# A change to a kernel

A Trainium2 kernel in Tile. Each change is traced through the code before it is run; then its result is given, and at the end why.

## The inputs

From the reference program:

~~~python
D_MODEL = 1024
BATCH = 1
SEQ = 1024
DEPTH = 1
DEC_BATCH = 1
DEC_SEQ = 512
PAST_LEN = 128
D_RNN = D_MODEL
RG_BLOCKS = 16
RG_BW = D_RNN // RG_BLOCKS
RG_C = 8.0
CONV_W = 4
CONV_LEFT = 2
HEAD_DIM = 64
HEADS_PER_GROUP = 8
ATT_GROUPS = ((128, 1), (512, 4), (2048, 16))
N_GROUPS = len(ATT_GROUPS)
ATT_W = N_GROUPS * HEADS_PER_GROUP * HEAD_DIM
ATT_OUT = HEADS_PER_GROUP * HEAD_DIM
ATT_BLOCK = 64
ROT_DIM = HEAD_DIM // 4
ROPE_THETA = 500000.0
D_FF = ((-(-8 * D_MODEL // 3) + 255) // 256) * 256
N_MOD = 6
EPS = 1e-6
NEG_INF = -1e30
IN_SPLITS = (D_RNN, 2 * D_RNN, 2 * D_RNN + ATT_W, 2 * D_RNN + 2 * ATT_W, 2 * D_RNN + 3 * ATT_W)
IN_COLS = 2 * D_RNN + 3 * ATT_W + 2 * D_MODEL
kernel_name = 'griffin_dilated_window_adaln_encoder'
_drawn_inputs = setup_inputs
def setup_inputs(seed: int = 0) -> dict:
    key = jax.random.key(seed)
    ks = jax.random.split(key, 24)
    def nrm(k, shape, s):
        return jax.random.normal(k, shape, jnp.float32) * s
    a0 = jax.random.uniform(ks[15], (DEPTH, 2, D_RNN), jnp.float32, minval=0.9, maxval=0.999)
    return {
        'x_prompt': nrm(ks[0], (BATCH, SEQ, D_MODEL), 1.0),
        'x_sample': nrm(ks[1], (DEC_BATCH, DEC_SEQ, D_MODEL), 1.0),
        'c_prompt': nrm(ks[2], (BATCH, D_MODEL), 1.0),
        'c_sample': nrm(ks[3], (DEC_BATCH, D_MODEL), 1.0),
        'w_ada': nrm(ks[4], (DEPTH, D_MODEL, N_MOD * D_MODEL), 0.5 * D_MODEL ** -0.5),
        'b_ada': nrm(ks[5], (DEPTH, N_MOD * D_MODEL), 0.01),
        'norm1_g': 1.0 + nrm(ks[6], (DEPTH, D_MODEL), 0.02),
        'w_in': nrm(ks[7], (DEPTH, D_MODEL, IN_COLS), D_MODEL ** -0.5),
        'conv_w': nrm(ks[8], (DEPTH, CONV_W, D_RNN), CONV_W ** -0.5),
        'conv_b': nrm(ks[9], (DEPTH, D_RNN), 0.01),
        'rg_wa': nrm(ks[10], (DEPTH, 2, RG_BLOCKS, RG_BW, RG_BW), RG_BW ** -0.5),
        'rg_ba': nrm(ks[11], (DEPTH, 2, RG_BLOCKS, RG_BW), 0.01),
        'rg_wx': nrm(ks[12], (DEPTH, 2, RG_BLOCKS, RG_BW, RG_BW), RG_BW ** -0.5),
        'rg_bx': nrm(ks[13], (DEPTH, 2, RG_BLOCKS, RG_BW), 0.01),
        'rg_lambda': jnp.log(a0) - jnp.log1p(-a0),
        'w_br_rnn': nrm(ks[16], (DEPTH, D_RNN, D_MODEL), D_RNN ** -0.5),
        'w_br_attn': nrm(ks[17], (DEPTH, ATT_OUT, D_MODEL), ATT_OUT ** -0.5),
        'w_out': nrm(ks[18], (DEPTH, D_MODEL, D_MODEL), D_MODEL ** -0.5),
        'norm2_g': 1.0 + nrm(ks[19], (DEPTH, D_MODEL), 0.02),
        'w_ffn_in': nrm(ks[20], (DEPTH, D_MODEL, 2 * D_FF), D_MODEL ** -0.5),
        'w_ffn_out': nrm(ks[21], (DEPTH, D_FF, D_MODEL), D_FF ** -0.5),
        'final_g': 1.0 + nrm(ks[22], (D_MODEL,), 0.02),
    }
def setup_inputs(seed=0):
    import zlib
    import numpy as np
    out = dict(_drawn_inputs(seed))
    spreads = {}
    factors = {'b_ada': 4.696,
     'norm1_g': 8.0,
     'conv_b': 8.0,
     'rg_ba': 41.61,
     'rg_bx': 37.085,
     'norm2_g': 8.0,
     'final_g': 8.057}
    for name, (base, spread) in spreads.items():
        noise = np.random.default_rng([zlib.crc32(name.encode()), seed]).standard_normal(out[name].shape)
        drawn = base * np.exp(spread * noise) if base else spread * noise
        out[name] = __import__('jax').numpy.asarray(drawn.astype(out[name].dtype))
    for name, factor in factors.items():
        out[name] = (out[name] * factor).astype(out[name].dtype)
    return out
~~~

## The kernel

This version passes the check below. Parts that the changes do not touch are left out, as marked.

~~~python
from collections import deque
from contextlib import ExitStack
import numpy as np
import concourse.bass as bass
import concourse.tile as tile
from concourse import mybir
from concourse._compat import with_exitstack
F32 = mybir.dt.float32
F32R = mybir.dt.float32r
BF16 = mybir.dt.bfloat16
AF = mybir.ActivationFunctionType
ALU = mybir.AluOpType
PSUM = bass.MemoryType.PSUM
P = 128
D = 1024
KD = 8
SEQS = ((0, 1024), (1024, 512))
T = 1536
NCH = 3
CH = 512
NT = 12
NFF = 22
# ... lines 23 to 30 stand in the diff
    blocks, tiles = [], []
    if g == 2:
        for i in range(NT):
            blocks.append((P * i, P))
            tiles.append((P * i, P, 256 if i < 8 else 384, [(i, 0, P)]))
        return blocks, tiles
    for base, n in SEQS:
        L = n // d
        for r in range(d):
            b = base + r * L
            if L == P:
                blocks.append((b, P))
                tiles.append((b, P, 64, [(len(blocks) - 1, 0, P)]))
# ... lines 44 to 46 left out
            for a, e in zip(edges[:-1], edges[1:]):
                blocks.append((b + a, e - a))
            for i in range(L // P):
                lo, hi = max(0, P * i - 64), min(L, P * i + 192)
                use = []
                for m in (first + i, first + i + 1):
                    o, w = blocks[m]
                    use.append((m, o - b - lo, w))
                tiles.append((b + lo, hi - lo, 64 if i == 0 else 0, use))
    return blocks, tiles
@with_exitstack
def encoder_kernel(
    ctx: ExitStack, tc: tile.TileContext,
    x, cT, c, w_ada1, w_ada2, b_ada1, vecs, final_g, w_in, w_bra, w_brb, w_out, w_fi, w_fo, gw,
    rope, mask, ident, y_prompt, y_sample, dbg=None, manual=True,
):
    nc = tc.nc
    v, s, g_, pe, sp = nc.vector, nc.scalar, nc.gpsimd, nc.tensor, nc.sync
    def dram(name, shape):
# ... lines 66 to 72 stand in the diff
    x1d = dram("x1d", [T, D])
    ffd = dram("ffd", [NFF, P, T])
    gtd = dram("gtd", [2, 2, D])
    if manual:
        ctx.enter_context(tc.manual_schedule())
    const = ctx.enter_context(tc.tile_pool(name="const", bufs=1))
    act1 = ctx.enter_context(tc.tile_pool(name="act1", bufs=6))
    wts = ctx.enter_context(tc.tile_pool(name="wts", bufs=2))
    tmp = ctx.enter_context(tc.tile_pool(name="tmp", bufs=2))
    psm = ctx.enter_context(tc.tile_pool(name="psm", bufs=4, space=PSUM))
    pss = ctx.enter_context(tc.tile_pool(name="pss", bufs=4, space=PSUM))
    def mmb():
        return psm.tile([P, CH], F32, tag="mm", name="mm")
    def sdb():
        return pss.tile([P, CH], F32, tag="sd", name="sd")
    idt = const.tile([P, P], F32, name="idt")
    vec = const.tile([P, 144], F32, name="vec")
    AB = const.tile([P, 4, 2, KD], F32, name="AB")
    mod = const.tile([P, 4, 2, KD], F32, name="mod")
    st = const.tile([P, 64], F32, name="st")
    side = deque()
    debt = [0.0]
    def drive(gen, rate=1.0):
        for _ in gen:
            debt[0] += rate
            while debt[0] >= 1.0:
                debt[0] -= 1.0
                if side:
                    side.popleft()()
    def drain():
        while side:
            side.popleft()()
    class Stream:
        def __init__(self, srcs, pool=wts, shape=(P, KD, P), raw="raw", hi="hi", lo="lo", rb=None):
            self.srcs, self.pool, self.shape = srcs, pool, list(shape)
            self.tags, self.rb = (raw, hi, lo), rb
            self.raws, self.parts = {}, {}
            self.nl = self.ns = 0
        def load(self, n):
            while self.nl < min(n, len(self.srcs)):
                t = self.pool.tile(self.shape, F32, tag=self.tags[0], bufs=self.rb, name="wraw")
                sp.dma_start(out=t, in_=self.srcs[self.nl])
# ... lines 115 to 120 stand in the diff
                lo = self.pool.tile(self.shape, F32R, tag=self.tags[2], name="wlo")
                split(t, hi, lo)
                self.parts[self.ns] = (hi, lo)
                self.ns += 1
        def get(self, i):
            self.load(i + 1)
            self.split(i + 1)
            return self.parts.pop(i)
        def ahead(self, i):
            self.load(i + 2)
            self.split(i + 2)
            self.load(i + 3)
    def split(t, hi, lo):
        s.copy(out=hi, in_=t)
        v.tensor_tensor(out=lo, in0=t, in1=hi.bitcast(F32), op=ALU.subtract)
    def mm3(ps, w, xs, nk, k0=0, first=True, last=True):
        hi, lo = w
        xh, xl = xs
        for k in range(k0, nk):
            a = first and k == 0
            z = last and k == nk - 1
# ... lines 142 to 149 left out
        v.reciprocal(out=dst, in_=b)
# ... lines 151 to 154 left out
    sp.dma_start(out=vec, in_=vecs)
    sp.dma_start(out=idt, in_=ident)
# ... lines 157 to 168 left out
    zs = Stream([w_in[i].rearrange("p (k m) -> p k m", k=KD) for i in zorder])
    p0s = ctx.enter_context(ExitStack())
    p0 = p0s.enter_context(tc.tile_pool(name="p0", bufs=1))
# ... lines 172 to 175 left out
    sp.dma_start(out=ct, in_=cT)
    sp.dma_start(out=cb, in_=c.partition_broadcast(P))
# ... lines 178 to 182 left out
        sp.dma_start(out=a, in_=x[t * P:(t + 1) * P, :])
# ... lines 184 to 223 left out
    def h_tiles():
        h.append(tuple(act1.tile([P, KD, CH], F32R, tag="a", name=nm) for nm in ("hh", "hl")))
    def h_tr(cc, k):
        ps = sdb()
# ... lines 228 to 230 left out
    def h_ev(cc, k, ps):
        hh, hl = h[cc]
        q = 0 if cc < 2 else 1
        tt = p0.tile([P, CH], F32, tag="ht", bufs=3, name="ht")
# ... lines 235 to 239 left out
    sp.dma_start(out=b1, in_=b_ada1)
# ... lines 241 to 272 left out
    def zgroup(w, cc, xs=None, nk=KD):
        hh, hl = xs if xs is not None else h[cc]
        hi, lo = w
        ps = mmb()
        W = (lambda k: hi[:, k], lambda k: lo[:, k])
        X = (lambda k: hh[:, k], lambda k: hl[:, k])
        half = nk // 2
        mm3(ps, W, X, half, last=False)
        yield None
        mm3(ps, W, X, nk, k0=half, first=False)
        yield ps
    zi = [0]
# ... lines 285 to 288 left out
        for cc in range(NCH):
# ... lines 290 to 308 left out
        for cc in range(1, NCH):
# ... lines 310 to 318 left out
    def mg_evac(i):
        def f(ps, cc):
            t = tmp.tile([P, CH], F32, tag="t2", name="gs")
            s.activation(out=t, in_=ps, func=AF.Sigmoid)
            g_.dma_start(out=gated[i, :, cc * CH:(cc + 1) * CH], in_=t)
        return f
# ... lines 325 to 331 left out
    with ExitStack() as sc:
        pr = sc.enter_context(tc.tile_pool(name="pr", bufs=1))
# ... lines 334 to 342 left out
        v.reciprocal(out=tb, in_=tb)
# ... lines 344 to 358 left out
            def f(ps, cc):
                o = 2 + cc * CH if cc < 2 else 1028
                s.copy(out=xp[:, o:o + CH], in_=ps)
            return f
        def gr_evac(gg):
            def f(ps, cc):
                s.copy(out=gg[:, cc * CH:(cc + 1) * CH], in_=ps)
# ... lines 366 to 369 left out
        for i in range(1):
            gparts.append([pr.tile([P, 4, P], F32R, name=f"g{nm}{i}") for nm in ("hi", "lo")])
# ... lines 372 to 381 left out
        def rnn_side(j, xp, gwp):
# ... lines 383 to 397 left out
            def gate(cc, dd):
                def f():
                    hi, lo = gwp
                    cols = slice(cc * CH, (cc + 1) * CH)
                    for a, nm in enumerate((f"r{dd}", f"i{dd}")):
                        q = 2 * dd + a
                        ps = sdb()
                        pe.matmul(ps, lhsT=hi[:, q], rhs=R["xh"][:, cols], start=True, stop=False)
                        pe.matmul(ps, lhsT=hi[:, q], rhs=R["xl"][:, cols], start=False, stop=False)
                        pe.matmul(ps, lhsT=lo[:, q], rhs=R["xh"][:, cols], start=False, stop=True)
                        s.activation(out=R[nm][:, cols], in_=ps, func=AF.Sigmoid,
                                     bias=vec[:, 56 + 8 * q + j:57 + 8 * q + j])
                return f
            def decay(dd):
                def f():
                    r, i = R[f"r{dd}"], R[f"i{dd}"]
                    a0 = R[f"a{dd}"] = big("a0")
                    s.activation(out=a0, in_=r, func=AF.Exp, scale=kk[:, 1, dd, j:j + 1])
                    s.activation(out=r, in_=r, func=AF.Tanh, scale=kk[:, 2, dd, j:j + 1])
                    g_.tensor_tensor(out=i, in0=i, in1=R["xc"], op=ALU.mult)
                    v.scalar_tensor_tensor(out=r, in0=a0, scalar=1.0, in1=r, op0=ALU.add, op1=ALU.mult)
                    v.tensor_scalar(out=a0, in0=r, scalar1=-1.0, scalar2=1.0, op0=ALU.mult, op1=ALU.add)
                    v.scalar_tensor_tensor(out=r, in0=a0, scalar=1.0, in1=r, op0=ALU.add, op1=ALU.mult)
# ... lines 421 to 425 left out
                def f():
                    r, i, a0 = R[f"r{dd}"], R[f"i{dd}"], R[f"a{dd}"]
                    v.tensor_tensor(out=i, in0=i, in1=r, op=ALU.mult)
                    for b0, n in SEQS:
                        a_, u_, o_ = a0[:, b0:b0 + n], i[:, b0:b0 + n], r[:, b0:b0 + n]
                        if dd:
                            a_, u_, o_ = a_[:, ::-1], u_[:, ::-1], o_[:, ::-1]
                        v.tensor_tensor_scan(out=o_, data0=a_, data1=u_, initial=0.0, op0=ALU.mult, op1=ALU.add)
# ... lines 434 to 473 left out
        drain()
    with ExitStack() as sc:
        pa = sc.enter_context(tc.tile_pool(name="pa", bufs=2))
        rp = pa.tile([P, 2, T], F32, name="rp", bufs=1)
        mk = pa.tile([P, 512], F32, name="mk", bufs=1)
        sp.dma_start(out=rp, in_=rope)
        sp.dma_start(out=mk, in_=mask)
        def fold(dst, cc, d):
            if cc < 2:
                n = CH // d
                return dst[:, 0:1024].rearrange("p (r l) -> p l r", r=d)[:, cc * n:(cc + 1) * n, :]
            return dst[:, 1024:T].rearrange("p (r l) -> p l r", r=d)
        def unf(t, d):
            return t.rearrange("p (l r) -> p l r", r=d)
        def rope_evac(dst, d, scale):
            def f(ps, cc):
                t1 = pa.tile([P, CH], F32, tag="t1", name="t1")
                sh = pa.tile([P, CH], F32, tag="sh", name="sh")
                cols = slice(cc * CH, (cc + 1) * CH)
                v.scalar_tensor_tensor(out=t1, in0=ps, scalar=scale, in1=rp[:, 0, cols], op0=ALU.mult, op1=ALU.mult)
                v.stream_shuffle(sh, ps, SHUF)
                v.scalar_tensor_tensor(out=sh, in0=sh, scalar=scale, in1=rp[:, 1, cols], op0=ALU.mult, op1=ALU.mult)
                v.tensor_tensor(out=fold(dst, cc, d), in0=unf(t1, d), in1=unf(sh, d), op=ALU.add)
            return f
        def v_evac(dst, d):
# ... lines 499 to 505 stand in the diff
            nfull = sum(1 for b in blocks if b[1] == P)
            pos = {b: n for n, b in enumerate(order)}
            vt = pa.tile([P, 16, P], F32, tag="vt", name="vt")
            def vts(lo, hi):
                def f():
                    ps = sdb()
                    n0 = order[lo]
                    w = blocks[n0][1]
                    for n in range(lo, hi):
                        o, w = blocks[order[n]]
                        pe.transpose(ps[:w, (n - lo) * P:(n - lo + 1) * P], vf[:, o:o + w], idt)
                    s.copy(out=vt[:w, lo:hi, :], in_=ps[:w, :(hi - lo) * P].rearrange("p (n m) -> p n m", m=P))
                return f
            slots = []
            for a, b in ((0, nfull), (nfull, len(order))):
                for lo in range(a, b, 4):
                    slots.append([vts(lo, min(lo + 4, b))])
            S = {}
            def stA(i):
                def f():
# ... lines 526 to 532 stand in the diff
                    for e in range(2):
                        r = slice(64 * e, 64 * e + 64)
                        pe.matmul(ps[e][:, :n], lhsT=qf[r, P * i:P * i + P], rhs=kf[r, ks:ks + n],
                                  start=True, stop=True)
# ... lines 537 to 546 stand in the diff
                def f():
                    use = tiles[i][3]
                    sm, ot = S[i]
                    ps = sdb().rearrange("p (b e m) -> p b e m", b=2, e=2)
                    pt = pa.tile([P, 2, 2, P], F32, tag="pt", name="pt")
                    for b, (m, o, w) in enumerate(use):
                        for e in range(2):
                            pe.transpose(ps[:w, b, e, :], sm[:, e, o:o + w], idt)
                    if len(use) == 2 and use[0][2] == use[1][2]:
                        v.tensor_copy(out=pt, in_=ps)
                    else:
                        for b, (m, o, w) in enumerate(use):
                            v.tensor_copy(out=pt[:w, b], in_=ps[:w, b])
                    S[i] = pt, ot
                return f
            def stC(i):
                def f():
                    use = tiles[i][3]
                    pt, ot = S.pop(i)
                    tt = i % 4
                    if tt == 0:
                        S["o"] = sdb()
                    ps = S["o"]
                    for e in range(2):
                        for b, (m, o, w) in enumerate(use):
                            pe.matmul(ps[:, tt * P + 64 * e:tt * P + 64 * e + 64], lhsT=pt[:w, b, e, :],
# ... lines 573 to 581 stand in the diff
                fs = []
                if 0 <= i - 2:
                    fs.append(stC(i - 2))
                if 0 <= i - 1 < NT:
                    fs.append(stB(i - 1))
                if i < NT:
                    fs.append(stA(i))
                slots.append(fs)
# ... lines 590 to 595 stand in the diff
                vf = pa.tile([P, T], F32, tag="vf", bufs=1, name="vf")
# ... lines 597 to 603 stand in the diff
    a2 = ctx.enter_context(ExitStack())
    act2 = a2.enter_context(tc.tile_pool(name="act2", bufs=4))
    def big2(nm, shape, dt=F32R):
        return act2.tile(shape, dt, tag="b", name=nm)
    att = []
    rnn = []
    def ada_slots(sl, first, last):
        def start():
            sp.dma_start(out=sl[:, 0:2, :], in_=c.partition_broadcast(P))
            s.activation(out=sl[:, 0:2, :], in_=sl[:, 0:2, :], func=AF.Silu)
            load(8 * first)
            load(8 * first + 1)
        def load(n):
            sp.dma_start(out=sl[:, 2 + n % 2, :], in_=w_ada2[8 + n])
        def ttr(n, q):
            def f():
                jk = tmp.tile([P, D], BF16, tag="t2", name="jk")
                v.tensor_tensor_reduce(out=jk, in0=sl[:, 2 + n % 2, :], in1=sl[:, q, :], scale=1.0, scalar=0.0,
                                       op0=ALU.mult, op1=ALU.add, accum_out=mod[:, n // 8, q, n % 8:n % 8 + 1])
                if q and n + 2 < 8 * last:
                    load(n + 2)
            return f
        def bias():
            bb = vec[:, 112:144].rearrange("p (a k) -> p a k", k=KD)
            for q in range(2):
                v.tensor_tensor(out=mod[:, first:last, q], in0=mod[:, first:last, q], in1=bb[:, first:last], op=ALU.add)
        return [start] + [ttr(n, q) for n in range(8 * first, 8 * last) for q in range(2)] + [bias]
    def gate_rows(i, m):
        ps = sdb()
        pe.transpose(ps[:16, :P], mod[:, m].rearrange("p a k -> p (a k)"), idt)
        gt = tmp.tile([16, P], F32, tag="t2", name="gt")
        s.copy(out=gt, in_=ps[:16, :P])
        g_.dma_start(out=gtd[i].rearrange("q (k p) -> (q k) p", p=P), in_=gt)
    def ada_second():
        def done():
            g2 = vec[:, 8:16].unsqueeze(1).to_broadcast([P, 2, KD])
            v.scalar_tensor_tensor(out=AB[:, 2], in0=mod[:, 2], scalar=1.0, in1=g2, op0=ALU.add, op1=ALU.mult)
            v.tensor_copy(out=AB[:, 3], in_=mod[:, 1])
# ... lines 642 to 689 stand in the diff
                cc = t // 4
                if t % 4 == 0:
                    att.append(big2("att", [P, 2, 4, CH]))
                ps = sdb()
                for j in range(4):
                    pe.transpose(ps[:, j * P:(j + 1) * P], a[:, j, :], idt)
                cols = slice((t % 4) * P, (t % 4 + 1) * P)
                ps3 = ps.rearrange("p (j m) -> p j m", j=4)
# ... lines 698 to 705 stand in the diff
                        tr(i - 2)
                    if i < NT:
                        work(i)
                        if i + 2 < NT:
                            load(i + 2)
                side.append(f)
# ... lines 712 to 717 stand in the diff
            rnn.append((rh, rl))
            def f(k):
                a = wts.tile([P, 2, CH], F32, tag="raw", name="rraw")
                sp.dma_start(out=a, in_=rnnd[k:k + 2, :, cc * CH:(cc + 1) * CH].rearrange("k p n -> p k n"))
# ... lines 722 to 741 stand in the diff
        glist = [(j + e, cc) for j in range(0, KD, 2) for cc in range(NCH) for e in range(2)]
        def gload(n):
            if n < KD * NCH:
                j, cc = glist[n]
# ... lines 746 to 756 stand in the diff
                if ps is not None:
                    v.tensor_tensor(out=gr, in0=ps, in1=gr, op=ALU.mult)
                yield
            for ps in zgroup(wb, cc, (att[cc][:, 0], att[cc][:, 1]), 4):
                if ps is not None:
                    v.tensor_tensor(out=ga, in0=ps, in1=ga, op=ALU.mult)
                    t = tmp.tile([P, CH], F32, tag="t2", name="mo")
# ... lines 764 to 786 stand in the diff
                if cc == 0:
                    ww[j] = was.get(j), wbs.get(j)
                if n == len(glist) - 3:
                    while side:
                        side.popleft()()
                if cc == 2 and j % 2 == 0:
                    was.load(j + 4)
                    wbs.load(j + 3)
                yield from mgroup(*ww[j], j, cc)
                gload(n + 2)
                if cc == 2:
                    was.split(j + 3)
# ... lines 799 to 804 stand in the diff
        drive(merge(), 0.7)
# ... lines 806 to 812 stand in the diff
        gt1 = {}
        def wo_tile(t):
            q = 0 if t < 8 else 1
            if q not in gt1:
                gt1[q] = pw.tile([P, D], F32, tag="gt", name="gt1")
                sp.dma_start(out=gt1[q], in_=gtd[0, q:q + 1, :].partition_broadcast(P).rearrange("p a d -> p (a d)"))
            xin = pw.tile([P, D], F32, tag="xin", bufs=2, name="xin")
            sp.dma_start(out=xin, in_=x[t * P:(t + 1) * P, :])
            mh, ml = ms.get(t)
            pp = [mmb(), mmb()]
            for k in range(KD):
                wh, wl_ = wo[k // 4]
                kk_ = k % 4
                for (lt, w) in ((mh, wh), (mh, wl_), (ml, wh)):
                    for e in range(2):
                        pe.matmul(pp[e], lhsT=lt[:, k], rhs=w[:, kk_, e * CH:(e + 1) * CH],
                                  start=(k == 0 and lt is mh and w is wh), stop=(k == KD - 1 and lt is ml))
                if k == 1:
                    ms.ahead(t)
                if k == KD - 1:
# ... lines 833 to 841 left out
            xs = pw.tile([P, D], F32, tag="xs", name="xs")
            rstd(st[:, 48:49], st[:, 2 * t:2 * t + 1], 1)
            v.tensor_scalar(out=xs, in0=xin, scalar1=st[:, 48:49], scalar2=None, op0=ALU.mult)
            def f():
                cc = t // 4
                if t % 4 == 0:
                    h2tiles(cc)
                cols = slice((t % 4) * P, (t % 4 + 1) * P)
                for b in range(2):
                    ps = sdb()
                    tt = tmp.tile([P, 4, P], F32, tag="t2", name="tt")
                    for n in range(4):
                        k = 4 * b + n
                        pe.transpose(ps[:, n * P:(n + 1) * P], xs[:, k * P:(k + 1) * P], idt)
                    for n in range(4):
                        k = 4 * b + n
                        s.activation(out=tt[:, n], in_=ps[:, n * P:(n + 1) * P], func=AF.Identity,
                                     scale=AB[:, 2, q, k:k + 1], bias=AB[:, 3, q, k:k + 1])
                    hi = h2[cc][0][:, 4 * b:4 * b + 4, cols]
                    v.tensor_copy(out=hi, in_=tt)
                    v.tensor_tensor(out=h2[cc][1][:, 4 * b:4 * b + 4, cols], in0=tt, in1=hi.bitcast(F32),
                                    op=ALU.subtract)
# ... lines 864 to 876 left out
    with ExitStack() as sc:
        pf = sc.enter_context(tc.tile_pool(name="pf", bufs=1))
        sg = {}
        def fg_evac(ps, cc):
            sg[cc] = pf.tile([P, CH], F32, tag="sg", bufs=4, name="sg")
# ... lines 882 to 891 left out
        def ffn_in():
# ... lines 893 to 896 left out
            for i in range(2, 2 * NFF):
# ... lines 898 to 902 left out
                if i == 2:
                    while side:
                        side.popleft()()
                    side.extend(ada_slots(act1.tile([P, 4, D], F32, tag="a", name="ada"), 3, 4))
                    side.append(lambda: gate_rows(1, 3))
                if i == 2 * NFF - 3:
                    fos.load(2)
                    fos.split(1)
                if i == 2 * NFF - 2:
                    ffs.load(2)
            ffs.split(1)
        drive(ffn_in(), 0.7)
    a2.close()
    with ExitStack() as sc:
        po = sc.enter_context(tc.tile_pool(name="po", bufs=1))
        fgb = po.tile([P, D], F32, name="fgb")
        sp.dma_start(out=fgb, in_=final_g.partition_broadcast(P))
        gt2 = {}
        n = 0
        for cc in range(NCH):
            q = 0 if cc < 2 else 1
            if q not in gt2:
# ... lines 925 to 932 stand in the diff
                fh, fl = ffs.get(n)
                wh, wl_ = fos.get(n)
                for t in range(4):
                    for k2 in range(2):
                        k = 2 * kp + k2
                        cols = slice(t * P, (t + 1) * P)
                        for (lt, w) in ((fh, wh), (fh, wl_), (fl, wh)):
                            for e in range(2):
                                pe.matmul(pp[t][e], lhsT=lt[:, k2, cols], rhs=w[:, k2, e * CH:(e + 1) * CH],
                                          start=(k == 0 and lt is fh and w is wh), stop=(k == NFF - 1 and lt is fl))
                    if t == 0:
# ... lines 944 to 955 stand in the diff
                    cols = slice(e * CH, (e + 1) * CH)
                    v.tensor_tensor(out=a[:, cols], in0=a[:, cols], in1=xs[t][:, cols], op=ALU.add)
                    s.activation(out=xs[t][:, cols], in_=a[:, cols], func=AF.Square,
                                 accum_out=st[:, 8 * e + t:8 * e + t + 1])
                v.tensor_tensor(out=st[:, 16 + t:17 + t], in0=st[:, t:t + 1], in1=st[:, 8 + t:9 + t], op=ALU.add)
                rstd(st[:, 20 + t:21 + t], st[:, 16 + t:17 + t], 1)
                if tt < 8:
                    dst = y_prompt[0, tt * P:(tt + 1) * P, :]
                else:
                    dst = y_sample[0, (tt - 8) * P:(tt - 7) * P, :]
                for e in range(2):
                    cols = slice(e * CH, (e + 1) * CH)
                    v.scalar_tensor_tensor(out=a[:, cols], in0=a[:, cols], scalar=st[:, 20 + t:21 + t],
                                           in1=fgb[:, cols], op0=ALU.mult, op1=ALU.mult)
                    (sp if last else g_).dma_start(out=dst[:, cols], in_=a[:, cols])
            if last:
                for t in range(4):
                    scale(t)
                    post(t)
            else:
# ... lines 976 to 982 stand in the diff
def cols(a):
    return np.ascontiguousarray(a.reshape(-1, KD, P).transpose(2, 0, 1)).reshape(P, -1)
def layouts(i):
    i = {k: np.asarray(a) for k, a in i.items()}
    w_ada, b_ada = i["w_ada"][0], i["b_ada"][0]
    o = {}
    o["x"] = np.concatenate([i["x_prompt"][0], i["x_sample"][0]], 0)
    o["c"] = np.concatenate([i["c_prompt"], i["c_sample"]], 0)
    o["cT"] = np.ascontiguousarray(o["c"].reshape(2, KD, P).transpose(2, 1, 0))
    sc1 = w_ada[:, D:2 * D].reshape(4, 2, P, 2, CH).transpose(3, 0, 2, 1, 4)
    o["w_ada1"] = np.ascontiguousarray(sc1).reshape(2, 4, P, D)
    rest = np.concatenate([w_ada[:, :D], w_ada[:, 2 * D:]], 1)
    o["w_ada2"] = np.ascontiguousarray(rest.T.reshape(40, P, D))
    o["b_ada1"] = np.ascontiguousarray(np.broadcast_to(b_ada[D:2 * D], (2, D)))
    rb = np.stack([i["rg_ba"][0], i["rg_bx"][0]], 1).reshape(4, D)
    conv_w = i["conv_w"][0].reshape(4, KD, P).transpose(2, 1, 0).reshape(P, 32)
    o["vecs"] = np.concatenate([
        cols(i["norm1_g"][0]), cols(i["norm2_g"][0]), conv_w, cols(i["conv_b"][0]),
        cols(rb), cols(i["rg_lambda"][0]), cols(b_ada[:D]), cols(b_ada[2 * D:].reshape(4, D))], 1)
    o["final_g"] = i["final_g"]
    o["w_in"] = tiled(i["w_in"][0])
    o["w_bra"] = tiled(i["w_br_rnn"][0])
# ... lines 1005 to 1033 left out
def kernel(**inputs):
# ... lines 1035 to 1039 left out
    for name in _INS:
        a = np.ascontiguousarray(host[name])
        arrays[f"in_{name}_dram"] = a
        args.append(nc.dram_tensor(f"in_{name}_dram", a.shape, mybir.dt.from_np(a.dtype), kind="ExternalInput").ap())
    for i, (shape, dtype) in enumerate(_OUTS):
        dt = mybir.dt.from_np(np.dtype(dtype))
        args.append(nc.dram_tensor(f"out_{i}_dram", shape, dt, kind="ExternalOutput").ap())
# ... lines 1047 to 1050 left out
~~~

## The check

Each version is built for the chip and then run in the instruction-level simulator with its race detector on. The run must end, and the outputs must be finite and agree with the reference within bounds. A version can fail by a data race, a semaphore race, a deadlock, NaN or inf, wrong values, a read of memory that it has not written, or a refusal by the build. The simulator fills memory that was never written with NaN and refuses most reads of bytes that still belong to an earlier tile. Tile gives a tile its slot at its first write; tiles of one tag take their slots in the order in which the code first writes them, while other ready work may be reordered; a deadlock over slots is found when the kernel is built.

## Change 1, to the kernel above

~~~diff
--- before.py
+++ after.py
@@ -23,8 +23,7 @@
 EPS = 1e-6
 DILS = (1, 4, 16)
 BIG = 1e30
-FILL, NR, NA = (1, 3, 5), 3, 3
-OW = 132
+FILL, NR, NA = (2, 5), 3, 3
 SHUF = list(range(8, 16)) + list(range(8)) + list(range(16, 32))
 def att_plan(g):
     d = DILS[g]
@@ -66,7 +65,8 @@
         if dbg is not None and name in dbg:
             return dbg[name]
         return tc.dram_tile(shape, F32, name=name)
-    od = [dram(f"od{g}", [T, 4, OW]) for g in range(3)]
+    od = [dram(f"od{g}", [T, 4, P]) for g in range(3)]
+    statd = dram("statd", [3, T, 16])
     rnnd = dram("rnnd", [KD, P, T])
     gated = dram("gated", [16, P, T])
     mergd = dram("mergd", [KD, P, T])
@@ -115,6 +115,7 @@
                 self.raws[self.nl] = t
                 self.nl += 1
         def split(self, n):
+            self.load(n)
             while self.ns < min(n, len(self.srcs)):
                 t = self.raws.pop(self.ns)
                 hi = self.pool.tile(self.shape, F32R, tag=self.tags[1], name="whi")
@@ -499,7 +500,7 @@
             def f(ps, cc):
                 s.copy(out=fold(dst, cc, d), in_=unf(ps, d))
             return f
-        def att_side(g, j, qf, kf, vf):
+        def att_side(g, j, qf, kf, vf, sg):
             blocks, tiles = att_plan(g)
             order = [b for b in range(len(blocks)) if blocks[b][1] == P] + \
                     [b for b in range(len(blocks)) if blocks[b][1] != P]
@@ -526,7 +527,7 @@
                     ks, n, mc, use = tiles[i]
                     tt = i % 4
                     if tt == 0:
-                        S["ot"] = pa.tile([P, 4, OW], F32, tag="ot", name="ot")
+                        S["ot"] = pa.tile([P, 4, P], F32, tag="ot", name="ot")
                     ot = S["ot"]
                     ps = [sdb(), sdb()]
                     sm = pa.tile([P, 2, 256], F32, tag="sm", bufs=2, name="sm")
@@ -537,10 +538,10 @@
                     for e in range(2):
                         v.tensor_tensor_reduce(out=sm[:, e, :n], in0=ps[e][:, :n], in1=mk[:, mc:mc + n],
                                                scale=1.0, scalar=BIG, op0=ALU.add, op1=ALU.min,
-                                               accum_out=ot[:, tt, P + e:P + e + 1])
+                                               accum_out=sg[:, i, 4 * j + e:4 * j + e + 1])
                     for e in range(2):
                         s.activation(out=sm[:, e, :n], in_=sm[:, e, :n], func=AF.Exp, scale=-1.0,
-                                     bias=ot[:, tt, P + e:P + e + 1], accum_out=ot[:, tt, P + 2 + e:P + 3 + e])
+                                     bias=sg[:, i, 4 * j + e:4 * j + e + 1], accum_out=sg[:, i, 4 * j + 2 + e:4 * j + 3 + e])
                     S[i] = sm, ot
                 return f
             def stB(i):
@@ -573,9 +574,11 @@
                                       rhs=vt[:w, pos[m], 64 * e:64 * e + 64],
                                       start=(b == 0), stop=(b == len(use) - 1))
                     if tt == 3:
-                        s.copy(out=ot[:, :, :P], in_=ps.rearrange("p (t m) -> p t m", m=P))
+                        s.copy(out=ot, in_=ps.rearrange("p (t m) -> p t m", m=P))
                         r0 = (i - 3) * P
                         g_.dma_start(out=od[g][r0:r0 + 4 * P, j, :].rearrange("(t p) m -> p t m", p=P), in_=ot)
+                        if i == NT - 1 and j == 3:
+                            g_.dma_start(out=statd[g].rearrange("(t p) m -> p t m", p=P), in_=sg)
                 return f
             nv = len(slots)
             for i in range(NT + 2):
@@ -590,6 +593,7 @@
             for fs in slots:
                 side.append(lambda fs=fs: [f() for f in fs])
         for g in range(3):
+            sg = pa.tile([P, NT, 16], F32, tag="sg", bufs=2, name="sg")
             for j in range(4):
                 qf = pa.tile([P, T], F32, tag="qk", bufs=4, name="qf")
                 kf = pa.tile([P, T], F32, tag="qk", bufs=4, name="kf")
@@ -597,7 +601,7 @@
                 drive(ztile(rope_evac(qf, DILS[g], -0.125)))
                 drive(ztile(rope_evac(kf, DILS[g], 1.0)))
                 drive(ztile(v_evac(vf, DILS[g])))
-                att_side(g, j, qf, kf, vf)
+                att_side(g, j, qf, kf, vf, sg)
         for _ in range(NA):
             drive(mg_tile())
         drain()
@@ -642,48 +646,54 @@
         return ada_slots(big2("ada", [P, 4, D], F32), 0, 3) + [done, lambda: gate_rows(0, 0)]
     with ExitStack() as sc:
         pc = sc.enter_context(tc.tile_pool(name="pc", bufs=2))
-        sm8 = pc.tile([P, 12, 16], F32, name="sm8", bufs=1)
         def comb():
             S = {}
+            ring = big2("ring", [P, 4096], F32)
+            def tok(a, g, t):
+                d = DILS[g]
+                src, tt = (a[0:1024], t) if t < 8 else (a[1024:T], t - 8)
+                n = P // d
+                return src.rearrange("(r l) m -> l r m", r=d)[tt * n:(tt + 1) * n]
             def load(t):
-                o3 = pc.tile([P, 3, 4, OW], F32, tag="o3", bufs=2, name="o3")
+                o3 = ring[:, (t % 2) * 1536:(t % 2 + 1) * 1536].rearrange("p (g m) -> p g m", g=3)
                 for g in range(3):
-                    d = DILS[g]
-                    if t < 8:
-                        src, tt = od[g][0:1024], t
-                    else:
-                        src, tt = od[g][1024:T], t - 8
-                    n = P // d
-                    src = src.rearrange("(r l) j m -> l r (j m)", r=d)[tt * n:(tt + 1) * n]
-                    sp.dma_start(out=o3[:, g].rearrange("p j m -> p (j m)"), in_=src)
+                    sp.dma_start(out=o3[:, g], in_=tok(od[g].rearrange("t j m -> t (j m)"), g, t))
                 S[t] = o3
+            s3 = pc.tile([P, 3, NT, 16], F32, name="s3", bufs=1)
+            w3 = pc.tile([P, 3, NT, 8], F32, name="w3", bufs=1)
+            u3 = pc.tile([P, NT, 8], F32, name="u3", bufs=1)
+            u4 = pc.tile([P, NT, 8], F32, name="u4", bufs=1)
+            def weights():
+                for g in range(3):
+                    for t in range(NT):
+                        sp.dma_start(out=s3[:, g, t, :], in_=tok(statd[g], g, t))
+            def weights2():
+                sv = s3.rearrange("p g t (j a e) -> p g a (t j) e", a=2, e=2)
+                wv = w3.rearrange("p g t (j e) -> p g (t j) e", e=2)
+                uv, uw = (a.rearrange("p t (j e) -> p (t j) e", e=2) for a in (u3, u4))
+                v.tensor_tensor(out=uv, in0=sv[:, 0, 0], in1=sv[:, 1, 0], op=ALU.min)
+                v.tensor_tensor(out=uv, in0=uv, in1=sv[:, 2, 0], op=ALU.min)
+                for g in range(3):
+                    v.tensor_tensor(out=wv[:, g], in0=uv, in1=sv[:, g, 0], op=ALU.subtract)
+                s.activation(out=w3, in_=w3, func=AF.Exp)
+                v.tensor_tensor(out=uv, in0=wv[:, 0], in1=sv[:, 0, 1], op=ALU.mult)
+                for g in (1, 2):
+                    v.tensor_tensor(out=uw, in0=wv[:, g], in1=sv[:, g, 1], op=ALU.mult)
+                    v.tensor_tensor(out=uv, in0=uv, in1=uw, op=ALU.add)
+                v.reciprocal(out=u3, in_=u3)
+                for g in range(3):
+                    v.tensor_tensor(out=w3[:, g], in0=w3[:, g], in1=u3, op=ALU.mult)
             def work(t):
                 o3 = S[t]
-                k = sm8
-                sh = [P, 4, 2]
-                mn = [o3[:, g, :, P:P + 2] for g in range(3)]
-                ls = [o3[:, g, :, P + 2:P + 4] for g in range(3)]
-                def w(i):
-                    return k[:, i, 0:8].rearrange("p (j e) -> p j e", e=2)
-                v.tensor_tensor(out=w(0), in0=mn[0], in1=mn[1], op=ALU.min)
-                v.tensor_tensor(out=w(0), in0=w(0), in1=mn[2], op=ALU.min)
+                full = [P, 8, 64]
                 for g in range(3):
-                    v.tensor_tensor(out=w(1 + g), in0=w(0), in1=mn[g], op=ALU.subtract)
-                s.activation(out=k[:, 4:7, 0:8], in_=k[:, 1:4, 0:8], func=AF.Exp)
-                for g in range(3):
-                    v.tensor_tensor(out=w(7 + g), in0=w(4 + g), in1=ls[g], op=ALU.mult)
-                v.tensor_tensor(out=w(10), in0=w(7), in1=w(8), op=ALU.add)
-                v.tensor_tensor(out=w(10), in0=w(10), in1=w(9), op=ALU.add)
-                v.reciprocal(out=w(11), in_=w(10))
-                for g in range(3):
-                    v.tensor_tensor(out=w(7 + g), in0=w(4 + g), in1=w(11), op=ALU.mult)
-                full = [P, 4, 2, 64]
-                for g in range(3):
-                    o = o3[:, g, :, 0:P].rearrange("p j (e m) -> p j e m", e=2)
-                    v.tensor_tensor(out=o, in0=o, in1=w(7 + g).unsqueeze(3).to_broadcast(full), op=ALU.mult)
-                a = pc.tile([P, 4, P], F32, tag="at", bufs=2, name="at")
-                v.tensor_tensor(out=a, in0=o3[:, 0, :, 0:P], in1=o3[:, 1, :, 0:P], op=ALU.add)
-                v.tensor_tensor(out=a, in0=a, in1=o3[:, 2, :, 0:P], op=ALU.add)
+                    o = o3[:, g].rearrange("p (h m) -> p h m", m=64)
+                    w = w3[:, g, t].unsqueeze(2).to_broadcast(full)
+                    (g_ if g == 0 else v).tensor_tensor(out=o, in0=o, in1=w, op=ALU.mult)
+                af = ring[:, 3072 + (t % 2) * 512:3072 + (t % 2 + 1) * 512]
+                a = af.rearrange("p (j m) -> p j m", j=4)
+                v.tensor_tensor(out=af, in0=o3[:, 1], in1=o3[:, 2], op=ALU.add)
+                v.tensor_tensor(out=af, in0=af, in1=o3[:, 0], op=ALU.add)
                 S[t] = a
             def tr(t):
                 a = S.pop(t)
@@ -698,8 +708,11 @@
                 hi = att[cc][:, 0, :, cols]
                 s.copy(out=hi, in_=ps3)
                 v.tensor_tensor(out=att[cc][:, 1, :, cols], in0=ps3, in1=hi.bitcast(F32), op=ALU.subtract)
+            weights()
             load(0)
             load(1)
+            side.extend([lambda: None] * 6)
+            side.append(weights2)
             for i in range(NT + 2):
                 def f(i=i):
                     if i >= 2:
@@ -712,6 +725,8 @@
         comb()
         while mgi[0] < 14:
             drive(mg_tile(), 0.8)
+        drain()
+    with ExitStack() as sc:
         def rnn_load(cc):
             rh = act1.tile([P, KD, CH], F32R, tag="a", name="rh")
             rl = act1.tile([P, KD, CH], F32R, tag="a", name="rl")
@@ -722,20 +737,9 @@
                 split(a, rh[:, k:k + 2], rl[:, k:k + 2])
             for k in range(0, KD, 2):
                 side.append(lambda k=k: f(k))
-        i0 = zi[0]
-        wl = [zs.get(i0), zs.get(i0 + 1)]
-        def last2():
-            for cc in range(NCH):
-                for n in range(2):
-                    for ps in zgroup(wl[n], cc):
-                        if ps is not None:
-                            mg_evac(14 + n)(ps, cc)
-                        yield
-                rnn_load(cc)
-        drive(last2(), 1.0)
-    wo = []
-    was = Stream([w_bra[j].rearrange("p (k m) -> p k m", k=KD) for j in range(KD)])
-    with ExitStack() as sc:
+        wo = []
+        was = Stream([w_bra[j].rearrange("p (k m) -> p k m", k=KD) for j in range(KD)])
+        ms = Stream([mergd[:, :, t * P:(t + 1) * P].rearrange("k p n -> p k n") for t in range(NT)])
         pb = sc.enter_context(tc.tile_pool(name="pb", bufs=2))
         wbs = Stream([w_brb[j].rearrange("p (k m) -> p k m", k=4) for j in range(KD)], pool=pb, shape=(P, 4, P), rb=1)
         gq = deque()
@@ -746,11 +750,28 @@
                 r = []
                 for e in range(2):
                     t = pb.tile([P, CH], F32, tag=f"g{e}", bufs=2, name="gt")
-                    sp.dma_start(out=t, in_=gated[8 * e + j, :, cc * CH:(cc + 1) * CH])
+                    g_.dma_start(out=t, in_=gated[8 * e + j, :, cc * CH:(cc + 1) * CH])
                     r.append(t)
                 gq.append(r)
-        gload(0)
-        gload(1)
+        i0 = zi[0]
+        wl = [zs.get(i0), zs.get(i0 + 1)]
+        def last2():
+            for cc in range(NCH):
+                for n in range(2):
+                    for ps in zgroup(wl[n], cc):
+                        if ps is not None:
+                            mg_evac(14 + n)(ps, cc)
+                        yield
+                    if cc == 2:
+                        was.split(n + 1)
+                        wbs.split(n + 1)
+                        if n == 0:
+                            wbs.load(2)
+                rnn_load(cc)
+                if cc == 1:
+                    side.append(lambda: (was.load(1), wbs.load(1), gload(0), gload(1)))
+                    side.append(lambda: was.load(2))
+        drive(last2(), 1.5)
         def mgroup(wa, wb, j, cc):
             gr, ga = gq.popleft()
             for ps in zgroup(wa, cc, rnn[cc]):
@@ -764,23 +785,23 @@
                     g_.tensor_tensor(out=t, in0=gr, in1=ga, op=ALU.add)
                     g_.dma_start(out=mergd[j, :, cc * CH:(cc + 1) * CH], in_=t)
                 yield
+        raws = deque()
+        def wload(k):
+            a = wts.tile([P, D], F32, tag="raw", name="woraw")
+            sp.dma_start(out=a, in_=w_out[k])
+            raws.append(a)
         def wo_load():
-            raws = deque()
-            def load(k):
-                a = wts.tile([P, D], F32, tag="raw", name="woraw")
-                sp.dma_start(out=a, in_=w_out[k])
-                raws.append(a)
             def f(k):
                 if k % 4 == 0:
                     wo.append(tuple(act1.tile([P, 4, D], F32R, tag="a", name=nm) for nm in ("woh", "wol")))
                 hi, lo = wo[k // 4]
                 split(raws.popleft(), hi[:, k % 4], lo[:, k % 4])
                 if k + 2 < KD:
-                    load(k + 2)
-            load(0)
-            load(1)
+                    wload(k + 2)
             for k in range(KD):
                 side.append(lambda k=k: f(k))
+                if k == 2:
+                    side.append(lambda: ms.split(1))
         def merge():
             ww = {}
             for n, (j, cc) in enumerate(glist):
@@ -799,6 +820,9 @@
                     was.load(j + 4)
                     wbs.split(j + 3)
                     wbs.load(j + 4)
+                if n == len(glist) - 5:
+                    wload(0)
+                    wload(1)
                 if n == len(glist) - 3:
                     wo_load()
         side.extend(ada_second())
@@ -806,7 +830,6 @@
     h2 = []
     with ExitStack() as sc:
         pw = sc.enter_context(tc.tile_pool(name="pw", bufs=1))
-        ms = Stream([mergd[:, :, t * P:(t + 1) * P].rearrange("k p n -> p k n") for t in range(NT)])
         def h2tiles(cc):
             pool, tag = (act1, "a") if cc == 0 else (act2, "b")
             h2.append(tuple(pool.tile([P, KD, CH], F32R, tag=tag, name=nm) for nm in ("h2h", "h2l")))
@@ -925,8 +948,8 @@
                 gt2[q] = po.tile([P, D], F32, tag="gt", name="gt2")
                 sp.dma_start(out=gt2[q], in_=gtd[1, q:q + 1, :].partition_broadcast(P).rearrange("p a d -> p (a d)"))
             pp = [[(mmb if t < 2 else sdb)() for e in range(2)] for t in range(4)]
-            xin = [po.tile([P, D], F32, tag="xin", bufs=4, name="xo") for t in range(4)]
-            xs = [po.tile([P, D], F32, tag="xs", bufs=4, name="xs") for t in range(4)]
+            xin = [po.tile([P, D], F32, tag="xin", bufs=8, name="xo") for t in range(4)]
+            xs = [po.tile([P, D], F32, tag="xs", bufs=8, name="xs") for t in range(4)]
             for t in range(4):
                 g_.dma_start(out=xin[t], in_=x1d[(4 * cc + t) * P:(4 * cc + t + 1) * P, :])
             for kp in range(NFF // 2):
@@ -944,12 +967,14 @@
                         ffs.ahead(n)
                         fos.ahead(n)
                 n += 1
+                if side:
+                    side.popleft()()
             last = cc == NCH - 1
-            def scale(t):
+            def scale(t, pp=pp, xs=xs, q=q):
                 for e in range(2):
                     cols = slice(e * CH, (e + 1) * CH)
                     v.tensor_tensor(out=xs[t][:, cols], in0=pp[t][e], in1=gt2[q][:, cols], op=ALU.mult)
-            def post(t):
+            def post(t, cc=cc, xin=xin, xs=xs, last=last):
                 tt = 4 * cc + t
                 a = xin[t]
                 for e in range(2):
@@ -976,7 +1001,7 @@
                 for t in range(4):
                     scale(t)
                 for t in range(4):
-                    post(t)
+                    side.append(lambda t=t, f=post: f(t))
 def tiled(w, m=P):
     k, n = w.shape
     return np.ascontiguousarray(w.reshape(k // P, P, n // m, m).transpose(2, 1, 0, 3)).reshape(n // m, P, (k // P) * m)
~~~

### Trace

1. The hunks, in order.
- `FILL` becomes `(2, 5)`; `OW` is removed.
- `od[g]` shrinks to `[T, 4, P]`; new DRAM tile `statd` `[3, T, 16]`.
- `Stream.split` first calls `self.load(n)`.
- `att_side` takes `sg`; `ot` is `[P, 4, P]`; the minima and sums go to `sg[:, i, 4j..4j+3]`; `sg` is stored to `statd[g]` at `i == 11, j == 3`.
- `sg` is a `pa` tile, tag "sg", `bufs=2`.
- `comb`: `o3` and `a` live in `ring` (act2, tag "b"); new `s3`, `w3`, `u3`, `u4`; `weights`, `weights2`.
- `drain()` closes the `pc` scope; `was`, `ms`, `wbs` are created earlier; `gload` moves to GpSimd.
- `last2` loads and splits `was`/`wbs`, rate 1.5.
- `wload(0)`, `wload(1)` move to `n == 19`; `ms.split(1)` is queued after `f(2)`.
- FFN out: `xin`, `xs` get `bufs=8`; `post` is deferred through `side`.

2. Are all of `sg`'s bytes written before the store? For j 0..3 and e 0..1, columns 4j+e and 4j+2+e cover 0..15; i 0..11 covers the rows. `stC(11)` of j = 3 is the last slot queued for the group, so every `stA` precedes it. With two buffers, group 2 waits only on group 0's store, traced long before. Covered.

3. Does the layout match on reading? `sv` splits the 16 columns as `(j a e)`, index 4j+2a+e: a = 0 the minimum, a = 1 the sum, as written. `w3` index 2j+e equals h in `o3[:, g]` viewed `(h m)`, since column j·128+e·64 = 64(2j+e). `tok` repeats the old un-dilation. The arithmetic of `weights2` equals the removed lines. The `drain()` of the attention scope precedes `weights()`, so `statd` is whole.

4. `ring`: `o3` slots 0..1535 and 1536..3071, `af` 3072..3583 and 3584..4095, exactly 4096. In `f(i)`, `tr(i-2)` reads the `af` half before `work(i)` rewrites it, and `load(i+2)` follows `work(i)`. All accesses are to one tile, tracked. The GpSimd multiply has SBUF operands only. Tag "b" holds `ring` plus three `att`: 4 of 4 slots. `drain()` finishes all readers of `ring` before `ada` needs a slot in `merge`.

5. `last2` against the `wts` pool, `bufs=2`. `wl` holds both "hi" and both "lo" slots. At cc = 2, n = 0: the last group on `wl[0]` is traced, then `was.split(1)` takes the freed slot; n = 1 does likewise with `wl[1]`. These writes wait only on matmuls already traced.

6. Tag "raw" in `last2`. Each zgroup yields twice, so four yields per cc, at rate 1.5 pops of 1, 2, 1, 2. During cc = 1 the four `rraw` loads of `rnn_load(0)` run. After cc = 1 `side` holds four `f(k)`, the `was.load(1)` lambda, and `was.load(2)`. In cc = 2: yield 1 pops `f(0)`, yield 2 pops `f(2)`, `f(4)`. Then `was.split(1)` runs before the lambda; the new `self.load(n)` loads raw 0 and splits it at once, which closes the `raws.pop` suspicion. `wbs.split(1)` loads and splits raw 0; `wbs.load(2)` reuses the single slot. Yield 3 pops `f(6)`; yield 4 pops the lambda (loads are no-ops, `gload(0)`, `gload(1)` run) and `was.load(2)`. `was.split(2)` consumes raw 1. Each raw is freed by a split traced next. `gated` rows 0, 8, 1, 9 were written earlier, assuming tile order 0..13; the omitted `mg_tile` and the use of `FILL` decide that, and `while mgi[0] < 14` fixes the count.

7. Start of `merge`. `side` holds `rnn_load(2)`'s four `f(k)`, then the ada list. Each `mgroup` yields four times, 2.8 pops; `rnn[2]` is first read at n = 4, after about 11 pops, so it is written. The act1 slots for `rnn[cc]` come from `h[cc]`, whose readers are traced before. At n = 4 (j = 0, cc = 2): `was.load(4)` loads raws 2, 3; after `mgroup`, `was.split(3)`, `was.load(4)` no-op. `wbs.load(3)` raw 2, `wbs.split(3)`, `wbs.load(4)` raw 3. n = 5: `was.split(4)`, `was.load(5)` loads raw 4; so raw 4 is outstanding. n = 10: `load(6)` raw 5; splits follow; n = 11 loads raw 6; n = 16 loads raw 7, `split(7)`; n = 17 `split(8)`. The "raw" slots are free by n = 19, so `wload(0)`, `wload(1)` take both.

8. `ms.split(1)` after `f(2)`. `wo_load` runs at n = 21, after `mgroup` (6, 2). `side` was emptied at the start of n = 21, so it holds f0, f1, f2, `ms.split(1)`, f3..f7. Left are n = 22, which is `glist[22]`: for j = 6 the order is (6,0),(7,0),(6,1),(7,1),(6,2),(7,2) at n = 18..23. Correction to the line above: n = 21 is (7, 1), n = 22 is (6, 2), n = 23 is (7, 2). Eight yields at 0.7 give 5 or 6 pops; the fourth pop comes within six yields, inside n = 22 or n = 23. `mergd[:, :, 0:128]` for all j was written by n = 19, so the read is of written bytes.

9. Which "raw" slot does that load get? Order of first writes: wo0, wo1, (f0) wo2, (f1) wo3, (f2) wo4, then the `ms` raw. After f2, wo3 and wo4 hold both slots. The `ms` raw needs wo3 released, which needs `split` in f3 on ScalarE and VectorE. But `ms.split(1)` traces `s.copy(out=hi, in_=t)` on ScalarE before f3's `s.copy`. The Trainium skill, "PSUM — Partial Sum Buffer", states the ScalarE and VectorE queues are strict FIFO. If Tile may reorder ready work, f3's split can be placed first: it writes `wo[0]` in act1, already allocated at f0, and frees wo3. The `ms` raw is then first written before wo5, as coded; wo5 waits for wo4's release in f4, which needs new act1 slots from `rnn[1]`, whose readers ended at n = 21. Under `tc.manual_schedule()` the traced order looks intended to be kept; what it does is not printed. In kept order ScalarE waits on the `ms` load, the load waits on wo3's release, and the release waits on ScalarE's later copy: a cycle.

10. Against the kernel's own discipline: `Stream.ahead` never holds more than two raws, while step 9 has three outstanding. In `wo_load` as coded, f(k) splits k and loads k+2, so two are always held; the insertion adds the third. The "hi" slot for `ms` also waits on `was` 6, last read at n = 22; that part resolves.

11. FFN tail. `side` pops one `post` per kp; 11 trips cover 4 posts. `bufs=8` holds two chunks; default arguments bind `cc`, `xin`, `xs`. `scale` frees PSUM at once. The `po` pool grows by 32 KiB after `a2.close()` frees 64 KiB; the total cannot be formed.

12. Weighing. Steps 2 to 8 and 11 close. Step 9 gives three live "raw" tiles on two slots, with the third's consumer ahead of the releasing copy in the manually fixed ScalarE order. A slot deadlock found at build is forecast; a pass needs the scheduler to hoist f3's split.

Verdict before the run: it deadlocks (chance of passing: 30 in 100).

### Result

The version deadlocked.

~~~text
DeadlockException: Deadlock detected!
Tile wraw_12412 (needed by I-12413, InstDMACopy from kernel.py::114) is waiting for a slot of tag 'raw' of pool 'wts' (bufs=2); all of that tag's slots are held by woraw_12376, woraw_12397.
If the tiles on a line above must be live at the same time, raise bufs= for their tag or give some of them another tag.
  line 1072, in kernel: with tile.TileContext(nc) as tc:
~~~

## Trying a fix

Step 9 found it: `wraw_12412` is the first `ms` raw; `woraw_12376` and `woraw_12397`, by that count `w_out` rows 3 and 4, hold both "raw" slots. The `ms` load must follow `f(6)`, the first split that frees a slot without `wload(k + 2)` refilling it.

~~~diff
--- before.py
+++ after.py
@@ -801,5 +801,5 @@
             for k in range(KD):
                 side.append(lambda k=k: f(k))
-                if k == 2:
+                if k == 6:
                     side.append(lambda: ms.split(1))
         def merge():
~~~

After `f(6)` only row 7 holds a "raw" slot, so the `ms` raw waits on a split already traced. Its pop is the eighth, after `merge`, when both `was` pairs are fully read. The left-out lines likely drain `side` before `wo_tile`, since `f(7)` was needed before too. The risk that remains is a race or wrong value that the deadlock hid. Chance of passing: 80 in 100.

The patched version passed the check.

The run confirms that the shift to `f(6)` clears the deadlock; the patched version was not run on a chip. It cures the fault, and the `ms` load now comes after the merge drive instead of within n = 23. That "must follow `f(6)`" is false: inside an earlier `f(k)`, between `split` and `wload(k + 2)`, a slot is free too. The drain before `wo_tile` was a guess about left-out lines. No run tested the other hunks alone.

## Why change 1 failed

The rule, from the message and the code: a tile waits until a slot of its tag is released, and a raw is released only after the `split` that reads it. Here that `split` stands in `f(3)`, traced after the `ms` copies that need the stalled load. The message names only the slot wait; the closing edge is likely the traced order, kept under `tc.manual_schedule()`.

Before the change, `ms` was created after the merge scope and `wo_load` queued no `ms.split` among the `f(k)`.

On a chip. The build stops while the instructions are being ordered, so no program exists and nothing reaches a chip.

The trace in hindsight. Step 9 decided it. Its doubt, whether the builder would hoist `f(3)`'s split, is settled: it did not. That step rested on a guess about `tc.manual_schedule()`; step 6 rested on the left-out `mg_tile`.

Step 8, "`wo_load` runs at n = 21, after `mgroup` (6, 2)": `glist[21]` is (7, 1); corrected there.

Step 8, "inside n = 22 or n = 23": `debt` is below 1 on entry, so the four yields of n = 22 give at most three pops and the fourth pop falls in n = 23. Step 6, "pops of 1, 2, 1, 2": `debt` carries over from earlier drives, but it is only 0.2 on entry here, so that count stands, with three pops before `was.split(1)`.

Step 9, "wo5 waits for wo4's release in f4": in that hoisted order the `ms` raw is split by copies traced before `f(4)`, so its slot could serve wo5 first. Step 10, "so two are always held": inside `f(k)` between `split` and `wload(k + 2)` only one is held, and after `f(6)`, where the patch puts the load, only row 7 is.

To carry over. When a load or split is inserted into a prefetch chain that shares its tag, list the tiles of that tag loaded but not yet read at the insertion point and compare with `bufs`. If they already fill it, check whether the releasing read must wait for the new tile's load or consumer, by the order kept on an engine, as here, or through another wait.
